# A change to a kernel

A Trainium2 kernel in raw Bass for eight cores. Each change is traced through the code before it is run; then its result is given, and at the end why.

## The inputs

From the reference program:

~~~python
D_MODEL = 1024
BATCH = 16
SEQ = 256
DEPTH = 2
DEC_BATCH = 8
DEC_SEQ = 1024
PAST_LEN = 512
GRID_W = 64
N_EVEN = (DEPTH + 1) // 2
N_ODD = DEPTH // 2
D_MIX = D_MODEL
D_FF = 4 * D_MODEL
EPS = 1e-6
GLA_HEADS = 4
GLA_DK_HEAD = (D_MODEL // 2) // GLA_HEADS
GLA_DV_HEAD = (3 * D_MODEL // 4) // GLA_HEADS
GLA_DK = GLA_HEADS * GLA_DK_HEAD
GLA_DV = GLA_HEADS * GLA_DV_HEAD
GLA_LOWRANK = 16
GLA_TAU = 16.0
GLA_CHUNK = 64
FNET_WIDTH = D_MIX - GLA_DV
FNET_GROUPS = 4
FNET_GROUP_DIM = FNET_WIDTH // FNET_GROUPS
EV_SIZES = (GLA_DK, GLA_DK, GLA_DV, GLA_DV, GLA_LOWRANK, GLA_LOWRANK, FNET_WIDTH)
EV_IN = sum(EV_SIZES)
GMLP_WIDTH = D_MIX // 2
GMLP_GROUPS = 4
GMLP_GROUP_DIM = GMLP_WIDTH // GMLP_GROUPS
GMLP_CHUNK = 128
CONV_WIDTH = D_MIX - GMLP_WIDTH
CONV_K = 3
OD_SIZES = (2 * GMLP_WIDTH, CONV_WIDTH, CONV_WIDTH, CONV_WIDTH)
OD_IN = sum(OD_SIZES)
N_MOD = 6
kernel_name = "hybrid_diffusion_gla_fnet_gmlp_shortconv_step"
def setup_inputs(seed: int = 0) -> dict:
    key = jax.random.key(seed)
    ks = iter(jax.random.split(key, 40))
    nrm = lambda shape, s: jax.random.normal(next(ks), shape, jnp.float32) * s
    D = D_MODEL
    st_shape = (DEC_BATCH, N_EVEN, GLA_HEADS, GLA_DK_HEAD, GLA_DV_HEAD)
    return {
        "x_prompt": nrm((BATCH, SEQ, D), 1.0),
        "x_sample": nrm((DEC_BATCH, DEC_SEQ, D), 1.0),
        "state_gla_fwd": nrm(st_shape, 0.5),
        "state_gla_bwd": nrm(st_shape, 0.5),
        "c": nrm((DEC_BATCH, D), 1.0),
        "c_ctx": nrm((D,), 1.0),
        "ada_w": nrm((DEPTH, D, N_MOD * D), 0.5 * D ** -0.5),
        "ada_b": nrm((DEPTH, N_MOD * D), 0.02),
        "norm_mix_g": 1.0 + nrm((DEPTH, D), 0.02),
        "norm_ffn_g": 1.0 + nrm((DEPTH, D), 0.02),
        "ffn_w1": nrm((DEPTH, D, D_FF), D ** -0.5),
        "ffn_w2": nrm((DEPTH, D_FF, D), D_FF ** -0.5),
        "ev_w_in": nrm((N_EVEN, D, EV_IN), D ** -0.5),
        "ev_w_out": nrm((N_EVEN, D_MIX, D), D_MIX ** -0.5),
        "gla_w2_f": nrm((N_EVEN, GLA_LOWRANK, GLA_DK), GLA_LOWRANK ** -0.5),
        "gla_b2_f": nrm((N_EVEN, GLA_DK), 0.5),
        "gla_w2_b": nrm((N_EVEN, GLA_LOWRANK, GLA_DK), GLA_LOWRANK ** -0.5),
        "gla_b2_b": nrm((N_EVEN, GLA_DK), 0.5),
        "gla_norm_g": 1.0 + nrm((N_EVEN, GLA_DV_HEAD), 0.02),
        "od_w_in": nrm((N_ODD, D, OD_IN), D ** -0.5),
        "od_w_out": nrm((N_ODD, D_MIX, D), D_MIX ** -0.5),
        "gmlp_ws": nrm((N_ODD, GMLP_GROUPS, GMLP_CHUNK, GMLP_CHUNK), GMLP_CHUNK ** -0.5),
        "gmlp_b": 1.0 + nrm((N_ODD, GMLP_GROUPS, GMLP_CHUNK), 0.02),
        "conv_w": nrm((N_ODD, CONV_K, CONV_WIDTH), CONV_K ** -0.5),
        "final_norm_g": 1.0 + nrm((D,), 0.02),
    }
~~~

## The kernel

This version passes the check below. Parts that the changes do not touch are left out, as marked.

~~~python
import contextlib
import numpy as np
import concourse.bass as bass
import concourse.mybir as mybir
from concourse.bass_utils import run_bass_kernel_spmd
F32 = mybir.dt.float32
BF16 = mybir.dt.bfloat16
AF = mybir.ActivationFunctionType
ALU = mybir.AluOpType
NCORES = 8
D = 1024
NSLOT = 3
T_ALL = 1536
NMB = 3
EPS = 1e-6
MO = (2, 0, 1)
XP = (2, 0, 1)
class Buf:
    _n = 0
    def __init__(self, name, excl=False):
        Buf._n += 1
        self.id = Buf._n
        self.name = name
        self.excl = excl
        self.w = {}
        self.r = {}
        self.dsem = None
        self.dcnt = 0
class Tracker:
    def __init__(self, nc, es):
        self.nc = nc
        self.es = es
        self.eng = {}
        for k, h in (("pe", nc.tensor), ("act", nc.scalar), ("dve", nc.vector),
                     ("pool", nc.gpsimd), ("sp", nc.sync)):
            sem = es.enter_context(nc.semaphore("sem_" + k))
            self.eng[k] = dict(h=h, sem=sem, cnt=0, seen={}, key=k)
        self.owners = []
        self.dead = False
    def _collect(self, e, reads, writes):
        need = {}
        def add(key, sem, val):
            if key == "pe" and e["key"] == "pe":
                return
            if e["seen"].get(key, 0) >= val:
                return
            if key not in need or need[key][1] < val:
                need[key] = (sem, val)
        for b in reads:
            for key, (sem, val) in b.w.items():
                add(key, sem, val)
            if b.excl:
                for key, (sem, val) in b.r.items():
                    if key != e["key"]:
                        add(key, sem, val)
        for b in writes:
            for key, (sem, val) in b.w.items():
                add(key, sem, val)
            for key, (sem, val) in b.r.items():
                add(key, sem, val)
        return need
    def _emit(self, e, need, fn):
        items = list(need.items())
        for key, (sem, val) in items[:-1]:
            e["h"].wait_ge(sem, val)
            e["seen"][key] = val
        ins = fn()
        if items:
            key, (sem, val) = items[-1]
            ins._wait_ge(sem, val)
            e["seen"][key] = val
        return ins
    @staticmethod
    def _rec(d, key, sem, val):
        old = d.get(key)
        if old is None or old[1] < val:
            d[key] = (sem, val)
    def op(self, ek, fn, reads=(), writes=(), sig=True):
        if self.dead:
            return None
        e = self.eng[ek]
        need = self._collect(e, reads, writes)
        ins = self._emit(e, need, fn)
        if sig:
            e["cnt"] += 1
            ins.then_inc(e["sem"], 1)
            val = e["cnt"]
        else:
            val = e["cnt"] + 1
        for b in reads:
            self._rec(b.r, ek, e["sem"], val)
        for b in writes:
            self._rec(b.w, ek, e["sem"], val)
        return ins
    def dma(self, qk, out, in_, owner, reads=(), writes=()):
        if self.dead:
            return None
        e = self.eng[qk]
        if owner.dsem is None:
            owner.dsem = self.es.enter_context(self.nc.semaphore("dsem_%d" % owner.id))
            self.owners.append(owner)
        need = self._collect(e, reads, writes)
        ins = self._emit(e, need, lambda: e["h"].dma_start(out=out, in_=in_))
        owner.dcnt += 16
        ins.then_inc(owner.dsem, 16)
        key = "dma%d" % owner.id
        for b in reads:
            self._rec(b.r, key, owner.dsem, owner.dcnt)
        for b in writes:
            self._rec(b.w, key, owner.dsem, owner.dcnt)
        return ins
    def barrier(self, engines=("pe", "act", "dve", "sp")):
        if self.dead:
            return
        targets = [(k, e["sem"], e["cnt"]) for k, e in self.eng.items() if e["cnt"] > 0]
        targets += [("dma%d" % b.id, b.dsem, b.dcnt) for b in self.owners if b.dcnt > 0]
        for ek in engines:
            e = self.eng[ek]
            for key, sem, val in targets:
                if key == ek and ek == "pe":
                    continue
                if e["seen"].get(key, 0) >= val:
                    continue
                e["h"].wait_ge(sem, val)
                e["seen"][key] = val
    def wait_all(self, ek, bufs):
        e = self.eng[ek]
        need = self._collect(e, [], bufs)
        for key, (sem, val) in need.items():
            e["h"].wait_ge(sem, val)
            e["seen"][key] = val
def _consts():
    c = {}
    def pack(t):
        u = np.ascontiguousarray(t, dtype=np.float32).view(np.uint32)
        u = ((u + 0x7FFF + ((u >> 16) & 1)) >> 16).astype(np.uint16)
        return np.ascontiguousarray(u).view(np.float32)
    s = np.arange(128)[:, None]
    t = np.arange(128)[None, :]
    cb = np.zeros((128, CB_W2), np.float32)
    cb[:, CB_ID:CB_ID + 128] = np.eye(128)
    cb[:, CB_TRI:CB_TRI + 128] = (s <= t) / 16.0
    cb[:, CB_TRI + 128:CB_TRI + 256] = (s >= t) / 16.0
    cb[:, CB_MASK:CB_MASK + 128] = (s <= t)
    cb[:, CB_MASK + 128:CB_MASK + 256] = (s >= t)
    a = np.arange(64)
    ang = 2 * np.pi * ((a[:, None] * a[None, :]) % 64) / 64.0
    for g in range(2):
        cb[g * 64:(g + 1) * 64, CB_CS + g * 64:CB_CS + (g + 1) * 64] = np.cos(ang)
        cb[g * 64:(g + 1) * 64, CB_CS + 128 + g * 64:CB_CS + 128 + (g + 1) * 64] = np.sin(ang)
    c["cbc"] = pack(cb)
    def trig(rows_, cols_, L):
        ang = 2 * np.pi * ((rows_[:, None] * cols_[None, :]) % L).astype(np.float64) / L
        sc = 1.0 / np.sqrt(64.0 * L)
        return (np.cos(ang) * sc).astype(np.float32), (-np.sin(ang) * sc).astype(np.float32)
    p = np.arange(128)
    d = np.zeros((128, 2, 8, 512), np.float32)
    for par in range(2):
        for jj in range(4):
            cc, ss = trig(2 * (128 * jj + p) + par, np.arange(512), 1024)
            d[:, 0, par * 4 + jj, :] = cc
            d[:, 1, par * 4 + jj, :] = ss
    c["dft"] = pack(d.reshape(128, 8192))
    d2 = np.zeros((128, 2, 2, 256), np.float32)
    for jj in range(2):
        cc, ss = trig(128 * jj + p, np.arange(256), 256)
        d2[:, jj, 0, :] = cc
        d2[:, jj, 1, :] = ss
    c["dft256"] = d2.reshape(128, 1024)
    return c
CB_ID, CB_TRI, CB_MASK, CB_CS, CB_W2, CB_WST, CB_N = 0, 128, 384, 640, 896, 1920, 2432
PP_GMIX, PP_GFFN, PP_ADAB, PP_CONV, PP_NG, PP_GFIN, PP_COND, PP_N = 0, 16, 32, 128, 140, 146, 154, 170
def build():
    nc = bass.Bass("TRN2", target_bir_lowering=False)
    def din(name, shape):
        return nc.dram_tensor(name, list(shape), F32, kind="ExternalInput").ap()
    def dout(name, shape):
        return nc.dram_tensor(name, list(shape), F32, kind="ExternalOutput").ap()
    x_d = din("xT", [NMB, 128, 8, 512])
    s0_d = [din("s0f", [4, 128, 192]), din("s0b", [4, 128, 192])]
    pp_d = din("pp", [128, PP_N])
    cbc_d = din("cbc", [128, CB_W2 // 2])
    cbw_d = din("cbw", [64, 1024])
    wst_d = din("wst", [128, 512])
    gbs_d = din("gbs", [33, 512])
    ada_d = din("adaw", [12, 128, 8192])
    evC_d = din("evC", [128, 8 * 288])
    evG_d = [din("evGa", [128, 8 * 512]), din("evGb", [128, 8 * 256])]
    evH_d = [din("evH01", [128, 2 * 8 * 448]), din("evH23", [128, 2 * 8 * 448 + 1024])]
    evO_d = din("evO", [128, 8192])
    odG_d = din("odG", [128, 8192])
    odH_d = din("odH", [128, 4096])
    odUV_d = din("odUV", [128, 8192])
    odO_d = din("odO", [128, 8192])
    w1_d = din("w1", [2, 4, 128, 8192])
    w2_d = din("w2", [2, 2, 2, 128, 8192])
    dft_d = din("dft", [128, 4096])
    y_d = dout("yT", [NMB, 128, 8, 512])
    ns_d = [dout("nsf", [2, 4, 128, 192]), dout("nsb", [2, 4, 128, 192])]
    with contextlib.ExitStack() as es:
        T = Tracker(nc, es)
        def sb(name, shape, dt=F32):
            return es.enter_context(nc.sbuf_tensor("sb_" + name, list(shape), dt))
        X = sb("X", [128, 24576], BF16)
        A = sb("A", [128, 24576], BF16)
        B = sb("B", [128, 8256], BF16)
        hT = sb("hT", [128, 8, T_ALL], BF16)
        slots = [sb("slot%d" % i, [128, 8192], BF16) for i in range(NSLOT)]
        slot_b = [Buf("slot%d" % i) for i in range(NSLOT)]
        cb = sb("cb", [128, CB_N], BF16)
        S2 = sb("S2", [128, 2, 192])
        pp = sb("pp", [128, PP_N])
        onesb = sb("onesb", [128, 128], BF16)
        ones33 = sb("ones33", [33, 128], BF16)
        gb33 = sb("gb33", [33, 512], BF16)
        cst = sb("cst", [128, 2])
        scT = sb("scT", [128, 16], BF16)
        modT = [sb("modT%d" % l, [128, 48, 2]) for l in range(2)]
        gscT = [sb("gscT%d" % l, [128, 2, 8, 2]) for l in range(2)]
        rstd = sb("rstd", [128, 512])
        lnr = sb("lnr", [128, 512])
        rstd_b = Buf("rstd")
        lnr_b = Buf("lnr")
        att = [sb("att%d" % i, [128, 512], BF16) for i in range(2)]
        att_b = [Buf("att0"), Buf("att1")]
        ntm = [sb("ntm%d" % i, [128, 512]) for i in range(2)]
        ntm_b = [Buf("ntm0"), Buf("ntm1")]
        relu_t = [sb("relu%d" % i, [128, 512], BF16) for i in range(2)]
        relu_b = [Buf("relu0"), Buf("relu1")]
        cb_b = Buf("cb")
        cbw_b = Buf("cbw")
        wst_b = Buf("wst")
        pp_b = Buf("pp")
        on_b = Buf("ones")
        gb_b = Buf("gb33")
        sc_b = Buf("scT")
        mod_b = [[Buf("mod") for _ in range(6)] for _ in range(2)]
        gsc_b = [[Buf("gsc") for _ in range(2)] for _ in range(2)]
        xall = X[:].bitcast(F32).rearrange("p (m c t) -> p m c t", m=NMB, c=8)
        xT = [xall[:, XP[m]] for m in range(NMB)]
        xT_b = [[Buf("x%d_%d" % (m, c)) for c in range(8)] for m in range(NMB)]
        hT_b = [[Buf("h%d_%d" % (m, c)) for c in range(8)] for m in range(NMB)]
        def ab(name, olds=()):
            b = Buf(name)
            for o in olds:
                for dct in (o.w, o.r):
                    for key, (sem, val) in dct.items():
                        Tracker._rec(b.r, key, sem, val)
            return b
        psf = [es.enter_context(nc.psum_tensor("psf%d" % i, [128, 512], F32)) for i in range(8)]
        psf_b = [Buf("psf%d" % i, excl=True) for i in range(8)]
        NPS = 6
        ps_rr = [0, 0]
        def PS():
            i = ps_rr[0] % NPS
            ps_rr[0] += 1
            return psf[i], psf_b[i]
        def PS2():
            i = NPS + ps_rr[1] % 2
            ps_rr[1] += 1
            return psf[i], psf_b[i]
        defer = []
        def pe_tick():
            for d in defer:
                d[0] -= 1
            while defer and defer[0][0] < 0:
                defer.pop(0)[1]()
        def pe_defer(n, fn):
            defer.append([n, fn])
        def pe_flush():
            while defer:
                defer.pop(0)[1]()
        side = []
        rate = [1]
        def side_pop(n=None):
            for _ in range(rate[0] if n is None else n):
                if side:
                    side.pop(0)()
        def mm(out, l, r, R, W, start=True, stop=True, sig=None):
            T.op("pe", lambda: nc.tensor.matmul(out, l, r, start=start, stop=stop), reads=R, writes=W,
                 sig=stop if sig is None else sig)
        def mmg(out, pairs, R, W, K=None):
            n = len(pairs)
            for i, (l, r) in enumerate(pairs):
                mm(out, l, r, R if K is None else R + [K[i]], W, start=(i == 0), stop=(i == n - 1))
        def group(out, pairs, R, W, K=None):
            pe_tick()
            mmg(out, pairs, R, W, K)
            side_pop()
        def act(out, in_, func, R, W, **kw):
            T.op("act", lambda: nc.scalar.activation(out=out, in_=in_, func=func, **kw), reads=R, writes=W)
        def tt(out, a, b, op, R, W):
            T.op("dve", lambda: nc.vector.tensor_tensor(out=out, in0=a, in1=b, op=op), reads=R, writes=W)
        def stt(out, a, scalar, b, op0, op1, R, W):
            T.op("dve", lambda: nc.vector.scalar_tensor_tensor(out=out, in0=a, scalar=scalar, in1=b, op0=op0, op1=op1),
                 reads=R, writes=W)
        def ts(out, a, s1, op0, R, W):
            T.op("dve", lambda: nc.vector.tensor_scalar(out=out, in0=a, scalar1=s1, scalar2=None, op0=op0), reads=R, writes=W)
        def cp(out, in_, R, W, eng):
            if eng == "act":
                T.op("act", lambda: nc.scalar.copy(out=out, in_=in_), reads=R, writes=W)
            else:
                T.op("dve", lambda: nc.vector.tensor_copy(out, in_), reads=R, writes=W)
        msl = lambda m: slice(m * 512, (m + 1) * 512)
        tsl = lambda j: slice(j * 128, (j + 1) * 128)
        v3 = lambda sl, k, n: sl[:, 0:k * n].rearrange("p (k n) -> p k n", k=k)
        CI = (1, 1, 0)
        WSEQ = []
        def wadd(name, n, src):
            WSEQ.append((name, n, src))
        def wada(l, b):
            wadd("ada%d_%d" % (l, b), 8192, ada_d[l * 6 + b])
# ... lines 313 to 341 left out
        def wpump():
            while wstate["issued"] < min(len(WSEQ), wstate["hold"]):
# ... lines 344 to 351 left out
                else:
                    T.dma("pool", slots[sl][:, 0:n], src, slot_b[sl], writes=[slot_b[sl]])
                wstate["issued"] += 1
        def wget(name):
            j = [i for i in range(len(WSEQ)) if WSEQ[i][0] == name and i not in wused][0]
            assert wstate["issued"] > j, name
            wused.add(j)
            return slots[wslot[j]], slot_b[wslot[j]]
        def wdone(slb):
            occ[slot_b.index(slb)] = None
            wpump()
        T.dma("sp", pp[:], pp_d, pp_b, writes=[pp_b])
        T.dma("sp", cb[:, 0:CB_W2].bitcast(F32), cbc_d, cb_b, writes=[cb_b])
        for c2 in range(4):
            T.dma("pool", xT[2][:, 2 * c2:2 * c2 + 2, :], x_d[2, :, 2 * c2:2 * c2 + 2, :], Buf("xld"),
                  writes=[xT_b[2][2 * c2], xT_b[2][2 * c2 + 1]])
        wpump()
        T.op("dve", lambda: nc.vector.memset(onesb[:], 1.0 / 1024), writes=[on_b])
        T.op("dve", lambda: nc.vector.memset(ones33[:], 1.0), writes=[on_b])
        T.op("dve", lambda: nc.vector.memset(cst[:, 0:1], EPS), writes=[on_b])
        T.op("dve", lambda: nc.vector.memset(cst[:, 1:2], 1.0), writes=[on_b])
        lr_b = [Buf("lr%d" % m) for m in range(3)]
        T.op("dve", lambda: nc.vector.memset(A[32:64, 21504:23040], 0.0), writes=lr_b)
        T.op("dve", lambda: nc.vector.memset(A[32:33, 21504:23040], 1.0), writes=lr_b)
        act(scT[:], pp[:, PP_COND:PP_COND + 16], AF.Silu, [pp_b], [sc_b])
        identb = cb[:, CB_ID:CB_ID + 128]
# ... lines 378 to 410 left out
        def sq_ring(t, olds):
            while defer:
                defer.pop(0)[1]()
            sqr["t"] = [t[:, i * 512:(i + 1) * 512] for i in range(8)]
            sqr["b"] = [ab("sq", olds) for _ in range(8)]
            return sqr["b"]
# ... lines 417 to 428 left out
            def fn():
                sq_pend[i] = 0
                mm(ps[:], onesb[:], t, [tb, on_b], [pb], start=first, stop=lastc, sig=True)
# ... lines 432 to 436 left out
        def rstd_calc(m):
            ps, pb = sbank[m]
            act(lnr[:], ps[:], AF.Ln, [pb, on_b], [lnr_b], bias=cst[:, 0:1])
            act(rstd[:], lnr[:], AF.Exp, [lnr_b], [rstd_b], scale=-0.5)
        def norm_steps(l, wh, m):
            ci = CI[m]
            shb = 0 if wh == 0 else 3
            def ap(c):
                stt(ntm[c % 2][:], xT[m][:, c, :], gscT[l][:, wh, c, ci:ci + 1], rstd[:], ALU.mult, ALU.mult,
                    [xT_b[m][c], rstd_b, gsc_b[l][wh]], [ntm_b[c % 2]])
                act(hT[:, c, msl(m)], ntm[c % 2][:], AF.Identity, [ntm_b[c % 2], mod_b[l][shb]], [hT_b[m][c]],
                    bias=modT[l][:, shb * 8 + c, ci:ci + 1])
            return [lambda: rstd_calc(m)] + [lambda c=c: ap(c) for c in range(8)]
        def final_steps(m):
            def ap(c):
                stt(xT[m][:, c, :], xT[m][:, c, :], pp[:, PP_GFIN + c:PP_GFIN + c + 1], rstd[:], ALU.mult, ALU.mult,
                    [xT_b[m][c], rstd_b, pp_b], [xT_b[m][c]])
                if c % 2 == 1:
                    T.dma("sp", y_d[m, :, c - 1:c + 1, :], xT[m][:, c - 1:c + 1, :], xT_b[m][c], reads=[xT_b[m][c - 1], xT_b[m][c]])
            return [lambda: rstd_calc(m)] + [lambda c=c: ap(c) for c in range(8)]
        pend = []
        def norm_end(m, nxt):
            st = final_steps(m) if nxt == "final" else norm_steps(nxt[0], nxt[1], m)
            while side:
                side.pop(0)()
            st[0]()
            side.extend(st[1:])
            side.append(lambda: pend.remove(m))
        def need(m):
            while m in pend:
                if side:
                    side.pop(0)()
                else:
                    defer.pop(0)[1]()
        def resid(l, b, oc, m, ps, pb):
            stt(xT[m][:, oc, :], ps[:], modT[l][:, b * 8 + oc, CI[m]:CI[m] + 1], xT[m][:, oc, :], ALU.mult, ALU.add,
                [pb, mod_b[l][b]], [xT_b[m][oc]])
# ... lines 474 to 496 left out
        def ffn(l, nxt):
# ... lines 498 to 503 left out
            def ada_next():
                if late:
                    ada_block(*late.pop(0))
            for hf in range(2):
# ... lines 508 to 523 left out
                for b in range(2):
                    sl, slb = wget("w2_%d%d" % (hf, b))
                    w = v3(sl, 16, 512)
                    last = hf == 1 and b == 1
                    pre = hf == 1 and b == 0
                    if pre:
                        sq_ring(B, B_all)
# ... lines 531 to 533 left out
                    for mi, m in enumerate(MO):
                        for o in range(4):
# ... lines 536 to 540 left out
                            if last:
                                stat(m, oc, 1)
                                if mi < 2:
                                    stat(MO[mi + 1], o, 0)
                            if pre and mi == 2:
                                stat(MO[0], o, 1)
                        if last:
# ... lines 548 to 554 left out
        def xhat(m, c):
            tt(xT[m][:, c, :], xT[m][:, c, :], rstd[:], ALU.mult, [rstd_b], [xT_b[m][c]])
        def modulate(m, c):
            ci = CI[m]
            sc = gscT[0][:, 0, c, ci:ci + 1]
            sh = modT[0][:, c, ci:ci + 1]
            R = [xT_b[m][c], gsc_b[0][0], mod_b[0][0]]
            if c % 2 == 0 or m != 2:
                act(hT[:, c, msl(m)], xT[m][:, c, :], AF.Identity, R, [hT_b[m][c]], scale=sc, bias=sh)
            else:
                T.op("dve", lambda: nc.vector.tensor_scalar(out=hT[:, c, msl(m)], in0=xT[m][:, c, :], scalar1=sc, scalar2=sh,
                                                            op0=ALU.mult, op1=ALU.add), reads=R, writes=[hT_b[m][c]])
        for c in range(8):
# ... lines 568 to 576 left out
        def xload(m):
            for c2 in range(2):
                T.dma("pool", xT[m][:, 4 * c2:4 * c2 + 4, :], x_d[m, :, 4 * c2:4 * c2 + 4, :], Buf("xld"),
                      writes=[xT_b[m][4 * c2 + i] for i in range(4)])
        xload(0)
        T.dma("pool", slots[0][:, 4096:6144], evG_d[1], evGb_b, writes=[evGb_w[0], evGb_b])
        xload(1)
        ada_block(0, 1)
        T.dma("pool", gt0, gbs_d, gtmp_b, writes=[gtmp_b])
        T.dma("pool", cb[0:64, CB_W2:CB_WST], cbw_d, cbw_b, writes=[cbw_b])
        for c in range(8):
            modulate(2, c)
        def carve(t, names):
            out = {}
            o = 0
            for nm, n in names:
                out[nm] = t[:, o:o + n]
                o += n
            return out, o
# ... lines 596 to 638 left out
        def head_block(m, work, skip, nper):
            unit = [0]
            def step():
                unit[0] += 1
                if unit[0] > skip:
                    for _ in range(nper):
                        if work:
                            work.pop(0)()
            ps, pb = PS()
            group(ps[0:32, :], [(wC[:, kc, 0:32], hT[:, kc, msl(m)]) for kc in range(8)], [slCb], [pb], hT_b[m])
            cp(lrT[0:32, msl(m)], ps[0:32, :], [pb], [lr_b[m]], "dve")
            step()
            for c2 in range(2):
                ps, pb = PS()
                group(ps[:], [(wC[:, kc, 32 + c2 * 128:32 + (c2 + 1) * 128], hT[:, kc, msl(m)]) for kc in range(8)],
                      [slCb], [pb], hT_b[m])
                cp(finT[:, c2, msl(m)], ps[:], [pb], [fin_b[m]], "dve")
                step()
            if m == MO[2]:
# ... lines 658 to 663 left out
            for g in (2 * m, 2 * m + 1):
                for e in range(2):
# ... lines 666 to 671 left out
                    for c2 in range(2):
# ... lines 673 to 676 left out
                        mm(ps[:, c2 * 256:(c2 + 1) * 256], lt, cs64, [fin_b[m], cb_b], [pb])
                    cp(xcs[:, j, :, :], ps[:].rearrange("p (c n) -> p c n", c=2), [pb], [xcs_b[j]], "dve")
                    step()
            while work:
# ... lines 681 to 694 left out
        def norm_work(m):
            return ([lambda c=c: stat(m, c, 1) for c in range(8)] + [pe_flush, lambda: rstd_calc(m)] +
                    [lambda c=c: (xhat(m, c), modulate(m, c)) for c in range(8)])
        hw = {}
        def proj(h):
            par = h % 2
            def getw():
                if h % 2 == 0 and "sl" not in hw:
                    hw["sl"], hw["b"] = wget("evH%d%d" % (h, h + 1))
                o = (h % 2) * 3584
                return hw["sl"][:, o:o + 3584].rearrange("p (k n) -> p k n", k=8), hw["b"]
            def gq(m):
                w, slb = getw()
                ps, pb = PS()
                group(ps[:], [(w[:, kc, 0:128], hT[:, kc, msl(m)]) for kc in range(8)], [slb], [pb], hT_b[m])
                act(q_[par][:, msl(m)], ps[:], AF.Copy, [pb], [q_b[par][m]], scale=128.0 ** -0.5)
            def gk(m):
                w, slb = getw()
                ps, pb = PS()
                group(ps[:], [(w[:, kc, 128:256], hT[:, kc, msl(m)]) for kc in range(8)], [slb], [pb], hT_b[m])
                cp(k_[par][:, msl(m)], ps[:], [pb], [k_b[par][m]], "dve")
            def gv(g):
                assert h < 2 or p2done[h % 2][g] == h - 2
                w, slb = getw()
                ps, pb = PS()
                pe_tick()
                for jj in range(2):
                    mmg(ps[:, jj * 192:(jj + 1) * 192], [(hT[:, kc, tsl(2 * g + jj)], w[:, kc, 256:448]) for kc in range(8)],
                        [slb] + hT_b[g // 2], [pb])
                cp(v_[par][:, 2 * g:2 * g + 2, :], ps[:, 0:384].rearrange("p (j n) -> p j n", j=2), [pb], [v_b[par][g]], "act")
            def fin():
                if h == 1:
                    wdone(hw["b"])
                    hw.clear()
# ... lines 729 to 731 left out
        def dft_groups():
            st = {}
            def gs(sq, c2):
# ... lines 735 to 743 left out
                group(ps[:, 0:256], prs, [slb, xcs_b[8 + 2 * sq], xcs_b[9 + 2 * sq]], [pb])
                if sq == 1 and c2 == 1:
                    wdone(slb)
                cp(hT[:, 6 + c2, 1024 + 256 * sq:1280 + 256 * sq], ps[:, 0:256], [pb], [hT_b[2][6 + c2]], "act" if c2 else "dve")
            def gl(c2):
                if "e" not in st:
# ... lines 750 to 771 left out
        SORD = (4, 5, 0, 1, 2, 3)
        def blocks(s):
            if s < 4:
                lo, hi = min(s, 3 - s), max(s, 3 - s)
                return ((0, lo), (1, hi)) if s < 2 else ((1, lo), (0, hi))
            return ((0, s), (1, s))
        def loc(d, g):
            if g >= 4:
                return g, d
            s = g if d == 0 else 3 - g
            return s, (d if s < 2 else 1 - d)
        def qview(t, s):
            bl = blocks(s)
            if s < 4:
                lo, hi = bl[0][1], bl[1][1]
                return t[:, 0:1024].rearrange("p (g t) -> p g t", t=256)[:, lo:hi + 1:hi - lo, :]
            return t[:, 256 * s:256 * (s + 1)].unsqueeze(1).to_broadcast([128, 2, 256])
        def stA(G):
            h, s = G // 6, SORD[G % 6]
            ps, pb = PS()
            for blk, (d, g) in enumerate(blocks(s)):
                for jj in range(2):
                    o = blk * 256 + jj * 128
                    mm(ps[:, o:o + 128], lrT[0:64, tsl(2 * g + jj)], w2aug(d, h), [lr_b[g // 2], cbw_b], [pb])
            i = G % 2
            act(ntm[i][:], ps[:], AF.Exp, [pb], [ntm_b[i]], scale=-1.0)
            act(relu_t[i][:], ntm[i][:], AF.Ln, [ntm_b[i], on_b], [relu_b[i]], bias=cst[:, 1:2])
        def stB(G):
            h, s = G // 6, SORD[G % 6]
            ps, pb = PS()
            i = G % 2
            for blk, (d, g) in enumerate(blocks(s)):
                for jj in range(2):
                    o = blk * 256 + jj * 128
                    mm(ps[:, o:o + 128], relu_t[i][:, o:o + 128], tri(d), [relu_b[i], cb_b], [pb])
            act(eb[G % 3], ps[:], AF.Exp, [pb], [eb_b[G % 3]], scale=-1.0)
            act(enb[i], ps[:], AF.Exp, [pb], [enb_b[i]])
        def stC1(G):
            h, s = G // 6, SORD[G % 6]
            par = h % 2
            ms = sorted(set(g // 2 for _, g in blocks(s)))
            e3 = eb[G % 3].rearrange("p (b t) -> p b t", b=2)
            n3 = enb[G % 2].rearrange("p (b t) -> p b t", b=2)
            tt(ke[par][:, s, :, :], qview(k_[par], s), n3, ALU.mult, [k_b[par][m] for m in ms] + [enb_b[G % 2]], [ke_b[par][s]])
            tt(qe[par][:, s, :, :], qview(q_[par], s), e3, ALU.mult, [q_b[par][m] for m in ms] + [eb_b[G % 3]], [qe_b[par][s]])
        def stC2(G):
            h, s = G // 6, SORD[G % 6]
            par = h % 2
            ps, pb = PS()
            pv = ps[:].bitcast(BF16)
            for blk in range(2):
                for jj in range(2):
                    o = blk * 256 + jj * 128
                    T.op("pe", lambda o=o, blk=blk, jj=jj: nc.tensor.transpose(pv[:, o:o + 128], ke[par][:, s, blk, jj * 128:(jj + 1) * 128], identb),
                         reads=[ke_b[par][s], cb_b], writes=[pb], sig=(blk == 1 and jj == 1))
            cp(ktk[G % 2], pv[:, 0:512], [pb], [kt_b[G % 2]], "dve")
        def pts(out, a, sc, R, W):
            T.op("pool", lambda: nc.gpsimd.tensor_scalar(out=out, in0=a, scalar1=sc, scalar2=None, op0=ALU.mult), reads=R, writes=W)
        def stD(G):
            h, s = G // 6, SORD[G % 6]
# ... lines 832 to 842 left out
            for n in range(2):
                for blk, (d, g) in enumerate(bl):
# ... lines 845 to 853 left out
                    spb = sp_b[par][d][g]
                    if n == 0 and s == 0:
                        T.op("pool", lambda: nc.gpsimd.tensor_copy(spv[par][:, d, j, :], S_), reads=[Sb_], writes=[spb])
                        tt(N_, S_, u, ALU.add, [Sb_, ub_], [Nb_])
                        cur[d] = 1 - cur[d]
                        continue
                    if n == 0 and s >= 4:
                        cp(S_, u, [ub_], [Sb_], "dve")
                        continue
                    if n == 0:
# ... lines 864 to 872 left out
                    pts(spv[par][:, d, j, :], S_, dec, [Sb_, eb_b[G1 % 3]], [spb])
                    if not (lastL and n == 1):
                        stt(N_, S_, dec, u, ALU.mult, ALU.add, [Sb_, eb_b[G1 % 3], ub_], [Nb_])
                        if k == 0:
                            cur[d] = 1 - cur[d]
                    if s >= 4 and n == 1:
                        col = blk * 256 + jj * 128 + (127 if d == 0 else 0)
                        pts(S_, S_, eb[G % 3][:, col:col + 1], [Sb_, eb_b[G % 3]], [Sb_])
                        T.dma("sp", ns_d[d][s - 4, h], S_, Sb_, reads=[Sb_])
            if lastL and h < 3:
                for d in range(2):
                    cur[d] = 1 - cur[d]
# ... lines 885 to 904 left out
        def p2b(h, g):
# ... lines 906 to 909 left out
            for jj in range(2):
# ... lines 911 to 913 left out
                for d in range(2):
                    if g >= 4 and jj == d:
                        continue
                    s, blk = loc(d, g)
# ... lines 918 to 927 left out
            def og():
                for jj in range(2):
                    o = sg[:, 2 * g + jj, h * 192:(h + 1) * 192]
                    stt(o, ps[:, jj * 192:(jj + 1) * 192], rs[:, c0 + jj:c0 + jj + 1], o, ALU.mult, ALU.mult,
                        [pb, rs_b, sg_b[g]], [sg_b[g]])
            return og
        def og_tr(j):
            m = j // 4
            pe_tick()
            ps, pb = PS()
            pv = ps[:].bitcast(BF16)
            for c in range(6):
                T.op("pe", lambda c=c: nc.tensor.transpose(pv[:, c * 128:(c + 1) * 128], sg[:, j, c * 128:(c + 1) * 128], identb),
                     reads=[sg_b[j // 2], cb_b], writes=[pb], sig=(c == 5))
            cp(hT[:, 0:6, tsl(j)], pv[:, 0:768].rearrange("p (c t) -> p c t", c=6),
               [pb], [hT_b[m][c] for c in range(6)], "act" if j % 2 else "dve")
        def xreload(m, olds):
            for c2 in range(2):
                b = xT_b[m][4 * c2]
                for i in range(4):
                    xb = xT_b[m][4 * c2 + i]
                    for o in olds:
                        for dct in (o.w, o.r):
                            for key, (sem, val) in dct.items():
                                Tracker._rec(xb.r, key, sem, val)
                T.dma("sp", xT[m][:, 4 * c2:4 * c2 + 4, :], x_d[m, :, 4 * c2:4 * c2 + 4, :], b,
                      writes=[xT_b[m][4 * c2 + i] for i in range(4)])
        for i, m in enumerate(MO):
            if i < 2:
                head_block(m, norm_work(MO[i + 1]), 6 if i == 0 else 3, 2)
            else:
                head_block(m, [], 0, 0)
        T.dma("pool", cb[:, CB_WST:CB_N], wst_d, wst_b, writes=[wst_b])
        cp(gb33[:], gt0, [gtmp_b], [gb_b], "dve")
        tt(gb33[32:33, :], gt0[32:33, :], gb33[32:33, :], ALU.subtract, [gtmp_b, gb_b], [gb_b])
        X_head = [b for r in xT_b for b in r]
# ... lines 964 to 974 left out
        SL = [[(St[0][d], S_b[0][d]), (S2[:, d, :], Buf("S2"))] for d in range(2)]
        cur = [0, 0]
        for d in range(2):
            T.dma("pool", St[0][d], s0_d[d][0], Buf("s0ld"), writes=[S_b[0][d]])
        fills = []
        P2ORD = (4, 5, 1, 2, 0, 3)
        NG = 24
# ... lines 982 to 991 left out
        def evO_start():
            opened.add("evO")
            ring = sq_ring(aa["xcs"][:, 0:4096], xcs_b)
            A_all.extend(ring)
        A_all = []
        for it in range(NG + 5):
            if it % 6 == 0 and it < NG:
                fills += proj(it // 6)
            if it == NG:
# ... lines 1001 to 1026 left out
            if fills:
                fills.pop(0)()
            if it % 6 == 5 and it < 18:
                ada_block(0, 2 + it // 6)
        xreload(1, q_b[1] + k_b[1] + v_b[1] + kt_b + [eb_b[0]])
# ... lines 1032 to 1037 left out
        for oc in range(8):
            evO(0, oc)
            if oc >= 2 and oc < 6:
                og_tr(4 + oc - 2)
        for oc in range(8):
# ... lines 1043 to 1059 left out
        for m in MO:
            need(m)
            for oc in range(8):
# ... lines 1063 to 1066 left out
                else:
                    cp(gcT[:, oc - 4, msl(m)], ps[:], [pb], [gc_bb[oc - 4][m]], "dve")
        wdone(slb)
        sl, slHb = wget("odH")
# ... lines 1071 to 1073 left out
        def cw(oc, k):
            return pp[:, PP_CONV + oc * 3 + k:PP_CONV + oc * 3 + k + 1]
# ... lines 1076 to 1095 left out
        def gmlp(j):
            m = j // 4
            pe_tick()
            ps, pb = PS()
            mm(ps[:], ones33[:], gb33[:], [on_b, gb_b], [pb], start=True, stop=False)
            for g in range(4):
                mm(ps[:, g * 128:(g + 1) * 128], v1[:, j, g * 128:(g + 1) * 128], wsT(g), [v1_b[j], wst_b], [pb],
                   start=False, stop=(g == 3))
            tt(hT[:, 0:4, tsl(j)], ps[:].rearrange("p (g t) -> p g t", g=4), uT[:, :, tsl(j)], ALU.mult,
               [pb] + [u_b[c][m] for c in range(4)], [hT_b[m][c] for c in range(4)])
# ... lines 1106 to 1119 left out
        for m in MO:
            for oc in range(8):
                odO(m, oc)
                if rest and oc % 2 == 1:
                    gmlp(rest.pop(0))
        ffn(1, "final")
        while defer or side:
            if defer:
                defer.pop(0)[1]()
            else:
                side.pop(0)()
        T.barrier(engines=("pe", "act", "dve", "sp", "pool"))
    return nc
_CACHE = {}
def _get_nc():
    if "nc" not in _CACHE:
        _CACHE["nc"] = build()
        _CACHE["consts"] = _consts()
    return _CACHE["nc"], _CACHE["consts"]
def _kmaj(w):
    k = w.shape[0] // 128
    return np.ascontiguousarray(w.reshape(k, 128, w.shape[1]).transpose(1, 0, 2).reshape(128, k * w.shape[1]))
def make_in_maps(inputs, consts):
# ... lines 1143 to 1152 left out
    pp[:, PP_NG:PP_NG + 6] = np.tile(f(inputs["gla_norm_g"])[0], 4).reshape(6, 128).T
# ... lines 1154 to 1192 left out
def gather(r):
    n = len(r)
    ys = [r[i]["yT"].transpose(0, 3, 2, 1).reshape(T_ALL, D) for i in range(n)]
    y_sample = np.stack([y[0:1024] for y in ys], axis=0)
    y_prompt = np.concatenate([y[1024:1536].reshape(2, 256, D) for y in ys], axis=0)
    nsf = np.concatenate([r[i]["nsf"].reshape(2, 1, 4, 128, 192) for i in range(n)], axis=0)
    nsb = np.concatenate([r[i]["nsb"].reshape(2, 1, 4, 128, 192) for i in range(n)], axis=0)
    return (y_prompt.astype(np.float32), y_sample.astype(np.float32),
            nsf.astype(np.float32), nsb.astype(np.float32))
def kernel(**inputs):
    nc, consts = _get_nc()
    maps = make_in_maps(inputs, consts)
    res = run_bass_kernel_spmd(nc, maps, core_ids=list(range(NCORES)))
    return gather(res.results)
~~~

## The check

Each version is built for the chip and then run in the instruction-level simulator with its race detector on. The run must end, and the outputs must be finite and agree with the reference within bounds. A version can fail by a data race, a semaphore race, a deadlock, NaN or inf, wrong values, a read of memory that it has not written, or a refusal by the build. The simulator fills memory that was never written with NaN and refuses most reads of bytes that still belong to an earlier tile.

## Change 1, to the kernel above

~~~diff
--- before.py
+++ after.py
@@ -40,7 +40,7 @@
     def _collect(self, e, reads, writes):
         need = {}
         def add(key, sem, val):
-            if key == "pe" and e["key"] == "pe":
+            if key == e["key"] and key in ("pe","dve"):
                 return
             if e["seen"].get(key, 0) >= val:
                 return
~~~

### Trace

1. The diff has one hunk, in `Tracker._collect`. The inner `add` used to return early only for pe waiting on pe; now it returns early when `key == e["key"]` and the key is "pe" or "dve". It touches the waits of VectorE on `sem_dve`. No buffer, bank, shape, increment or DMA key changes.

2. Which waits vanish? `op` records `_rec(b.w, ek, e["sem"], val)` under key "dve". A later dve op that reads or writes the same `Buf` called `add("dve", sem_dve, val)`, and `_emit` attached `_wait_ge(sem_dve, val)`. After the change `add` returns at once, so no VectorE instruction waits on `sem_dve`. Waits for "act", "pool", "pe" and "dma%d" keys are untouched, and `then_inc(e["sem"], 1)` still runs, so counts seen by other engines agree as before.

3. First VectorE instructions: `memset(onesb)`, `memset(ones33)`, `memset(cst[:, 0:1])`, `memset(cst[:, 1:2])`, all `writes=[on_b]`. These touch disjoint bytes, so dropping waits 1, 2, 3 costs nothing here.

4. Next pair: `memset(A[32:64, 21504:23040], 0.0)` then `memset(A[32:33, 21504:23040], 1.0)`, both `writes=lr_b`. Partition 32, columns 21504 to 23039, is written twice, increments 5 and 6. Before, the second waited for `sem_dve >= 5`. Now nothing stands between them. Does engine order close it? VectorE's queue is strict FIFO, and the Trainium skill's VectorE page says a DRAIN normally keeps the next op from starting until the pipe empties, but calls this a start-to-start gap and not a data-visibility fence. So the write-after-write is without a semaphore; whether the detector flags it depends on its model of same-engine writes.

5. Read-after-write pairs are stronger. In the xhat path, `xhat(m, c)` issues `tt(xT[m][:, c, :], xT[m][:, c, :], rstd[:], ...)` on dve, writing `xT_b[m][c]`. `modulate(2, c)` for odd c issues `nc.vector.tensor_scalar(out=hT..., in0=xT[m][:, c, :])` on dve. Whether another dve op lies between them for m = 2 depends on partly left-out lines; for m other than 2 `modulate` goes to ACT, whose wait on dve remains.

6. A pair wholly printed: `cp(gb33[:], gt0, ..., "dve")` followed directly by `tt(gb33[32:33, :], gt0[32:33, :], gb33[32:33, :], ALU.subtract, [gtmp_b, gb_b], [gb_b])`. The copy writes 512 bf16 columns of partitions 0 to 32; the next VectorE instruction reads row 32 of those bytes. Formerly the subtract waited for the copy's count through `gb_b.w["dve"]`. Does another wait on the subtract cover it? `gtmp_b` is written by a DMA whose value the copy has already put in `seen`, so `need` is now empty and the subtract carries no wait at all. No VectorE instruction intervenes.

7. Does the chip order that pair? The VectorE page of the Trainium skill states that the DRAIN does not make a same-engine read-after-write safe: with no semaphore between two consecutive DVE ops, a tail copy read about 32 stale columns. Nothing in the kernel closes the pair.

8. Further places: in `stD`, `tt(N_, S_, u, ALU.add, ...)` writes state that a later `stt(N_, S_, dec, u, ...)` reads on VectorE. Some lines are left out, and `pts` on gpsimd supplies waits to pool only for what pool read; with `pts` reading `S_` and the `stt` writing the other buffer, no pool wait is certain to stand in for the lost one. `resid` accumulates `xT[m][:, oc, :]` in place, and `final_steps` scales the same columns on dve; there the chain through `stat` and ACT's `rstd_calc`, ending in `rstd_b`, may transitively order them.

9. Could a semaphore race or deadlock come first? Removing waits adds no cycle: every remaining wait targets an increment already issued in program order. `sem_dve` has one incrementing engine, so waits by others still name one increment.

10. Could values go wrong before the detector speaks? If the simulator executes VectorE instructions in order, the values stay right; the finding would be the missing order itself. NaN is no likelier.

11. Weighing: the pairs of steps 4 and 6 are fully printed, adjacent on VectorE, overlapping, and without any wait; step 6 is a true read-after-write that the Trainium skill calls unsafe. The race detector is on. The exemption is right for pe because matmuls complete in program order; VectorE has no such statement for visibility. The forecast is a data race, first perhaps at the memsets on `A`, with step 6 as the certain case; the remaining doubt is a detector that treats one engine's own order as enough.

Verdict before the run: it fails with a data race (chance of passing: 10 in 100).

### Result

The version failed with a data race.

~~~text
RaceCondition: Single-core race (core 0)
WRITE(sb_A) without proper synchronization with prior op WRITE(sb_A) which is DVE instruction #5, but this WRITE is only synchronized with DVE instructions through #0.
Prior Instruction I-56 : DVE Memset out=[dt.bfloat16@sb_A_set+807936:[[24576, 32], [1, 1536]]] mode=Const constant=0  update:S[sem_dve]++1
Current Instruction I-57 : DVE Memset out=[dt.bfloat16@sb_A_set+807936:[[24576, 1], [1, 1536]]] mode=Const constant=16256  update:S[sem_dve]++1
~~~

## Why change 1 failed

Another version passed the same check. Against the failing version:

~~~diff
--- before.py
+++ after.py
@@ -40,7 +40,7 @@
     def _collect(self, e, reads, writes):
         need = {}
         def add(key, sem, val):
-            if key == e["key"] and key in ("pe","dve"):
+            if key == e["key"] and key in ("pe","pool"):
                 return
             if e["seen"].get(key, 0) >= val:
                 return
~~~

The message names the two memsets on `A`: zeros into `A[32:64, 21504:23040]`, then ones into `A[32:33, 21504:23040]`, both `writes=lr_b`. They are VectorE increments 5 and 6, after four memsets on `on_b`.

The deciding rule is the checker's, taken from the message: VectorE's program order does not order two overlapping writes. The second must be synchronized through #5, and was "only synchronized with DVE instructions through #0".

The edited test `key == e["key"] and key in ("pe","dve")` makes `add` return before it can record `sem_dve >= 5`, so `_emit` attaches no wait. The shown hunk replaces "dve" by "pool". VectorE then waits on its own count again; this cures the reported race, as in the passing kernel before the change. It also drops the waits of Pool on `sem_pool` that `_collect` made, which the simulator accepted; on a chip that is not run and not settled by the pass.

For the chip the named pair is unclear. Both outputs start at partition 32, so the VectorE page's model does not hold the second memset, yet that page measures stale reads, not write after write. It does show that a same-engine read after write without a wait can be harmed.

The trace in hindsight. The forecast was right. Step 4 decided it: the message names that pair and #5. The result settles its doubt about the detector.

Step 2 is false in "no VectorE instruction waits on `sem_dve`": `T.barrier` exempts only pe, so dve still waits there on `sem_dve`, too late to help.

Step 7 is false in "Nothing in the kernel closes the pair", and so is step 11's "the certain case" as far as a chip goes: `gb33[:]` starts in quadrant 0 and `gb33[32:33, :]` in quadrant 1, so the VectorE page's model holds the subtract until the copy finishes. No semaphore orders it; the checker's report on it is not run. The passing version restores that wait.

Steps 5 and 8 rested partly on left-out lines.

To carry over. When a change to a dependency tracker drops an engine's waits on itself, look for the first overlapping pair on that engine, write after write included, and ask whether any other wait orders it; for VectorE this checker does not accept queue order.
